# A change to a kernel

A Trainium2 kernel in raw Bass. Each change is traced through the code before it is run; then its result is given, and at the end why.

## The inputs

From the reference program:

~~~python
D_MODEL = 1024
BATCH = 1
SEQ = 128
DEPTH = 1
DEC_BATCH = 1
DEC_SEQ = 512
PAST_LEN = 128
GRID_W = 64
Q_BLOCK = 128
RMS_EPS = 1e-6
ROPE_THETA = 10000.0
N_MOD = 6
H_A = 8
KV_A = 2
HD_A = 128
H_B = 8
Q_LORA = 256
KV_LORA = 128
NOPE_B = 128
ROPE_B = 64
VD_B = 128
N_EXPERTS = 64
TOP_K = 8
N_GROUPS = 8
TOPK_GROUPS = 4
D_EXPERT = 256
D_SHARED = 256
ROUTED_SCALE = 2.5
EXPERT_BLOCK = 128
IN_SIZES = (H_A * HD_A, KV_A * HD_A, KV_A * HD_A, Q_LORA, KV_LORA, ROPE_B, D_MODEL, D_MODEL)
D_IN = H_A * HD_A + 2 * KV_A * HD_A + Q_LORA + KV_LORA + ROPE_B + 2 * D_MODEL
kernel_name = 'hybrid_gqa_mla_moe_diffusion_step'
~~~

The reference program's inputs, by name, type and shape:

~~~text
x_prompt: float32 [1, 128, 1024]
x_sample: float32 [1, 512, 1024]
c: float32 [1, 1024]
cache_gqa_k: float32 [1, 1, 2, 128, 128]
cache_gqa_v: float32 [1, 1, 2, 128, 128]
cache_mla_ckv: float32 [1, 1, 128, 128]
cache_mla_krope: float32 [1, 1, 128, 64]
c_ctx: float32 [1024]
w_mod: float32 [1, 1024, 6144]
b_mod: float32 [1, 6144]
norm1_g: float32 [1, 1024]
norm2_g: float32 [1, 1024]
w_in: float32 [1, 1024, 4032]
gqa_qn: float32 [1, 128]
gqa_kn: float32 [1, 128]
mla_qa_g: float32 [1, 256]
mla_kva_g: float32 [1, 128]
w_qb: float32 [1, 256, 1536]
w_kvb: float32 [1, 128, 2048]
mla_qn_nope: float32 [1, 128]
mla_qn_rope: float32 [1, 64]
mla_kn_nope: float32 [1, 128]
mla_kn_rope: float32 [1, 64]
w_oa: float32 [1, 1024, 1024]
w_ob: float32 [1, 1024, 1024]
w_out: float32 [1, 1024, 1024]
w_router: float32 [1, 1024, 64]
router_bias: float32 [1, 64]
w_e1: float32 [1, 64, 1024, 256]
w_e3: float32 [1, 64, 1024, 256]
w_e2: float32 [1, 64, 256, 1024]
w_s1: float32 [1, 1024, 256]
w_s3: float32 [1, 1024, 256]
w_s2: float32 [1, 256, 1024]
~~~

## The kernel

This version passes the check below. Parts that the changes do not touch are left out, as marked.

~~~python
from contextlib import ExitStack
import numpy as np
import concourse.bass as bass
from concourse import mybir
F32 = mybir.dt.float32
F32R = mybir.dt.float32r
I32 = mybir.dt.int32
ALU = mybir.AluOpType
ACT = mybir.ActivationFunctionType
AX_X = mybir.AxisListType.X
AX_XY = mybir.AxisListType.XY
P = 128
D = 1024
SEQ, LAT, PAST = 128, 512, 128
TOK = SEQ + LAT
NT = TOK // P
KT = D // P
# ... lines 18 to 21 left out
HA, KVA, HD = 8, 2, 128
# ... lines 23 to 25 left out
NE, TOPK, NG, TOPG = 64, 8, 8, 4
FE = 256
ROUTED_SCALE = 2.5
BIG = 1e30
OVF = TOK * TOPK // P
NBLK = NE + OVF
RING = 4
# ... lines 33 to 42 left out
    def at(self, off, *shape, rows=P):
        n = int(np.prod(shape))
        t, base = (self.tensors[0], 0) if off < self.border else (self.tensors[1], self.border)
        v = t[0:rows, off - base:off - base + n]
        if len(shape) == 2:
            v = v.rearrange("p (a b) -> p a b", a=shape[0])
        if len(shape) == 3:
            v = v.rearrange("p (a b c) -> p a b c", a=shape[0], b=shape[1])
        return v
# ... lines 52 to 55 left out
def build(nc, I, O, S, ctx):
    def sb(name, shape, dt=F32):
        return ctx.enter_context(nc.sbuf_tensor(name, shape, dt))
    def sem(name):
        return ctx.enter_context(nc.semaphore(name))
    M_H, M_OA, M_OB, M_R, M_SC, M_TB = 0, 5120, 10240, 15360, 31744, 40320
    M_END = M_TB + 9728
    mem_at = -(-nc.sbuf_base // 32) * 32
    mem = Mem(sb("mem_h", [P, M_OA]), sb("mem", [P, M_END - M_OA]), M_OA)
# ... lines 65 to 67 left out
    ident = sb("ident", [P, P])
    cols = sb("cols", [P, 84])
    modc = sb("modc", [P, 16, 2])
    small = sb("small", [P, 128])
    nhalf = sb("nhalf", [P, 16])
    psum = ctx.enter_context(nc.psum_tensor("psum", [P, 4096], F32))
    def bank(b, n=1):
        return psum[:, b * 512:(b + n) * 512]
# ... lines 76 to 115 left out
    rows = mem.at(M_SC + 5120, 128, rows=84)
# ... lines 117 to 127 left out
    class Chain:
        def __init__(self, eng, s, n=0):
            self.eng, self.s, self.n = eng, s, n
        def __call__(self, ins):
            self.n = self.n + 1
            ins.then_inc(self.s, 1)
            self.eng.wait_ge(self.s, self.n)
    with nc.Block() as block:
# ... lines 136 to 184 left out
        def _(act):
# ... lines 186 to 196 left out
            for t in range(NT):
                y = min(t, 1)
                act.wait_ge(s_xT, t + 1)
                for k in range(4, 8):
                    ins = act.activation(hT[:, k, t * P:(t + 1) * P],
# ... lines 202 to 205 left out
        def _(dve):
# ... lines 207 to 224 left out
            for t in range(NT):
                y = min(t, 1)
                dve.wait_ge(s_xT, t + 1)
                for k in range(4):
                    ins = dve.tensor_scalar(hT[:, k, t * P:(t + 1) * P],
# ... lines 230 to 332 left out
    with nc.Block() as block:
# ... lines 334 to 357 left out
        def _(pe):
# ... lines 359 to 376 left out
            def turn(i):
                pe.wait_ge(s_zn, i + 1)
                if i >= 2:
                    pe.wait_ge(s_ze, i - 1)
                    if remainder_of(i - 2):
                        pe.wait_ge(s_zl, remainder_of(i - 2))
                kind = CHUNKS[UNITS[i][0]][0]
                src = out_rows(i)
                for j in range({"q": 4, "kv": 2, "lat": 4}[kind]):
                    tr = pe.transpose(bank(4 + i % 2)[:, j * P:(j + 1) * P], src[:, j * P:(j + 1) * P], ident[:, :])
                tr.then_inc(s_zT, 1)
# ... lines 388 to 402 left out
        def _(act):
# ... lines 404 to 426 left out
            def untangle(i):
# ... lines 428 to 431 left out
                if kind == "q":
                    h = 4 * (c // 3)
                    ins = act.activation(qT[:, h:h + 4, t * P:(t + 1) * P], ps.rearrange("p (h t) -> p h t", h=4),
                                         ACT.Copy)
                elif kind == "kv":
                    ins = take_keys(ps, key_col(t))
                else:
# ... lines 439 to 441 left out
                    ins = take_latent(ps, key_col(t))
# ... lines 443 to 480 left out
        def _(dve):
# ... lines 482 to 486 left out
            def over(g, w):
# ... lines 488 to 493 left out
            def sums(i):
# ... lines 495 to 497 left out
                if kind == "lat":
                    for j, (a, w) in enumerate(((0, QL), (256, KVL), (384, ROPE))):
                        ins = dve.tensor_reduce(ss[:, j:j + 1], q[:, a:a + w], AX_X, ALU.add)
# ... lines 501 to 506 left out
            def apply(i):
# ... lines 508 to 532 left out
                for a, b in ((0, h), (h, 0)):
                    ins = dve.tensor_tensor(r3[:, :, a:a + h], n3[:, :, b:b + h],
# ... lines 535 to 537 left out
            def lows(ps, col, keys, rope):
                if keys:
                    ins = dve.tensor_tensor(kLoA[:, :, col:col + P], ps[:, 0:256].rearrange("p (g t) -> p g t", g=KVA),
                                            kHiA[:, :, col:col + P].bitcast(F32), ALU.subtract)
                if rope:
                    ins = dve.tensor_tensor(krLo[:, col:col + P], ps[:, 3 * P:4 * P],
# ... lines 544 to 599 left out
    def attend(kind, oT, q_of, k_of, v_of, at):
# ... lines 601 to 625 left out
        with nc.Block() as block:
# ... lines 627 to 814 left out
            else:
                @block.gpsimd
                def _(pool):
                    def split(h):
# ... lines 819 to 823 left out
                        pool.tensor_tensor(ql, qT[:, h, :], qh.bitcast(F32), ALU.subtract).then_inc(s["ql"], 1)
# ... lines 825 to 827 left out
                    def rotate(t):
                        def over(v, w):
# ... lines 830 to 841 left out
                        pool.tensor_tensor(rc, rn, over(CqB[:, t, :], ROPE), ALU.mult).then_inc(s["rx"], 1)
# ... lines 843 to 864 left out
            def _(dve):
# ... lines 866 to 876 left out
                def remainder(h):
# ... lines 878 to 880 left out
                    dve.scalar_tensor_tensor(out=two(ql), in0=pQ, scalar=qk_gain, in1=two(qh.bitcast(F32)),
                                             op0=ALU.mult, op1=ALU.subtract).then_inc(s["ql"], 1)
                def rope_remainder(h):
                    low = q_of(h)[2][ROPE:P, :]
                    dve.wait_ge(s["qe"], 2 * h)
                    dve.tensor_tensor(low, pZ[ROPE:P, 0:TOK], low.bitcast(F32), ALU.subtract).then_inc(s["ql"], 1)
                def row_sums(t):
                    dve.wait_ge(s["rq"], t + 1)
                    dve.tensor_reduce(rss, rsq, AX_X, ALU.add).then_inc(s["rd"], 1)
                    dve.wait_ge(s["rd"], t + 1)
                    dve.tensor_scalar(rss, rss, 1.0 / ROPE, EPS, ALU.mult, ALU.add).then_inc(s["rm"], 1)
                def maximum(n):
                    t = TILES[n][1]
                    dve.wait_ge(s["S"], n + 1)
# ... lines 895 to 964 left out
    with nc.Block() as block:
        @block.tensor
        def _(pe):
# ... lines 968 to 975 left out
            def turn(h):
                pe.wait_ge(sk["kn"], h + 1)
                if h:
                    pe.wait_ge(sk["e"], h)
                else:
                    pe.wait_ge(sk["q_ms"], 1)
                for kt in range(NK):
                    tr = pe.transpose(pKT[:, kt * P:(kt + 1) * P], kn[h % 2][:, kt * P:(kt + 1) * P], ident[:, :])
                tr.then_inc(sk["T"], 1)
# ... lines 985 to 1041 left out
        def _(dve):
# ... lines 1043 to 1048 left out
            def norm(h):
                dve.wait_ge(sk["rs"], h + 1)
                dve.wait_ge(sk["v"], h + 1)
                dve.tensor_tensor(kn[h % 2].rearrange("p (k d) -> p k d", k=NK), pKV[h % 2][:, :, 0:NOPE],
                                  krs[h % 2].unsqueeze(2).to_broadcast([P, NK, NOPE]), ALU.mult).then_inc(sk["kn"], 1)
# ... lines 1054 to 1059 left out
            dve.scalar_tensor_tensor(out=halved(qB[0][1]), in0=pQ0, scalar=qk_gain, in1=halved(qB[0][0].bitcast(F32)),
                                     op0=ALU.mult, op1=ALU.subtract).then_inc(sk["q_l"], 1)
# ... lines 1062 to 1086 left out
    HALF = TOK // 2
# ... lines 1088 to 1099 left out
    part = [mem.at(M_TB + 6784 + HALF * f, HALF) for f in range(2)]
# ... lines 1101 to 1104 left out
    with nc.Block() as block:
# ... lines 1106 to 1113 left out
        def _(sp):
            def load_mod(c, b):
                if not (isinstance(c, int) and c < 2):
                    sp.wait_ge(sg["ma"], c - 1)
                sp.dma_start(wmh[b], w_mod_v[:, :, bass.ds(c * MC + 2 * D, MC)]).then_inc(s_wmh[b], 16)
                sp.dma_start(brow[b][0:1, :], I["b_mod"][:, bass.ds(c * MC + 2 * D, MC)]).then_inc(s_wmh[b], 16)
            def load(phase, c, j, b):
# ... lines 1121 to 1126 left out
                for q, (w, o) in enumerate((((w_in_v, C_GA), (w_oa_v, 0)), ((w_in_v, C_GB), (w_ob_v, 0)))[phase]):
                    sp.dma_start(wraw[b][:, q], w[:, :, bass.ds(j * P + o, P)]).then_inc(s_mw[b], 16)
# ... lines 1129 to 1168 left out
        def _(act):
# ... lines 1170 to 1185 left out
            def store_mod(c, b):
                act.wait_ge(sg["mo"], c)
                act.dma_start(S["mod_rows"][:, bass.ds(c * MC - MC, MC)], mrow[1 - b]).then_inc(s_mrow[1 - b], 16)
            def do(phase, c, j, b, last=False):
# ... lines 1190 to 1200 left out
                for f in range(2):
                    ins = act.activation(sig[f], bank(4 * b + f)[:, 0:HALF], ACT.Sigmoid)
                ins.then_inc(sg["sig"], 1)
# ... lines 1204 to 1217 left out
        def _(pool):
            def weights_lo(phase, c, j, b):
                if isinstance(c, int) and c == 0:
                    return
                for q in range(2):
                    pool.wait_ge(sg["wh"], 2 * c + q - 1)
                    pool.tensor_tensor(wlo[b][:, q, :, :], wraw[b][:, q], whi[b][:, q, :, :].bitcast(F32),
                                       ALU.subtract).then_inc(sg["wl"], 1)
            over_chunks(pool, weights_lo)
        @block.vector
        def _(dve):
            def rows_lo(n, hi, lo, raw):
                for k in range(KT):
                    dve.wait_ge(sg["xh"], 8 * n + k + 1)
                    dve.tensor_tensor(lo[:, k, :], raw[:, k, :], hi[:, k, :].bitcast(F32), ALU.subtract).then_inc(sg["xl"], 1)
            def accumulate(c, b):
                dve.wait_ge(s_wmh[b], 16 * c + 32 - 16 * b)
                for k in range(KT):
                    for y in range(2):
                        if k:
                            dve.wait_ge(sg["mac"], 16 * c + 2 * k + y - 1)
                        ins = dve.scalar_tensor_tensor(out=macc[b][y], in0=wmh[b][:, k, :],
# ... lines 1240 to 1242 left out
                        ins.then_inc(sg["mac"], 1)
                dve.wait_ge(sg["mac"], 16 * c + 16)
                dve.sem_inc(sg["ma"], 1)
            def combine(phase, c, j, b):
# ... lines 1247 to 1253 left out
                for f in range(2):
# ... lines 1255 to 1258 left out
                    else:
                        dve.tensor_tensor(part[f], sig[f], y, ALU.mult).then_inc(sg["x"], 1)
                if phase == 1:
                    dve.wait_ge(sg["x"], 2 * c - 14)
                    for f in range(2):
                        m = mT[:, bass.ds(j, 1), f * HALF:(f + 1) * HALF].rearrange("p a t -> p (a t)")
                        dve.tensor_tensor(m, m, part[f], ALU.add).then_inc(sg["m"], 1)
# ... lines 1266 to 1271 left out
    h2T = hT
# ... lines 1273 to 1278 left out
    sc = mem.at(M_OB + 3584, NT, NE)
    RS1, RS2 = small[:, 0:1], small[:, 1:2]
    sel = mem.at(M_OB + 3904, NT, NE)
    wn = mem.at(M_OB + 4224, NT, NE)
    rsc = mem.at(M_OB + 4544, 576)
# ... lines 1284 to 1287 left out
    tri, ones = cst[:, 0:128], cst[:, 128:256]
    enum, gtri, pnum = cst[:, 256:320], cst[:, 320:384], cst[:, 384:385]
    triX, triI = cst[0:NE, 385:449], cst[0:NE, 449:513]
    recs = mem.at(M_SC + 8192, NT * TOPK, 4).bitcast(I32)
    kidx = mem.at(M_SC + 8352, NT * TOPK).bitcast(I32)
    tabs = mem.at(M_TB + 9288, NBLK + RING + 1, 4).bitcast(I32)
    SLOT = (1, 0, 3, 2)
    w13 = [mem.at(M_R + 6144 * SLOT[u], 2, KT, FE) for u in range(RING)]
    w2 = [mem.at(M_R + 6144 * SLOT[u] + 4096, 2, D) for u in range(RING)]
    gainb = mem.at(M_SC + 2048, D)
    SH = RING - 1
    s_cst = sem("s_cst")
    s_rec = sem("s_rec")
    s_tin = sem("s_tin")
    s_tz = sem("s_tz")
    s_shw = sem("s_shw")
    s_sel = sem("s_sel")
# ... lines 1305 to 1311 left out
    sr = {n: sem(f"s_r_{n}") for n in names}
    sh = {n: sem(f"s_sh_{n}") for n in ("h", "si", "g", "T", "te", "y", "ye")}
    def shared_up(pe, t, out):
        for k in range(KT):
            mm = pe.matmul(out.rearrange("p (a n) -> p a n", a=2), h2T[:, k, t * P:(t + 1) * P],
# ... lines 1317 to 1323 stand in the diff
        dve.wait_ge(sr["sc"], t + 1)
        chain(dve.tensor_tensor(bia, sc[:, t, :], rbias, ALU.add))
        for g in range(NG):
            ins = dve.max(gm8[:, g, :], bia[:, g * 8:g * 8 + 8])
        chain(ins)
        chain(dve.tensor_tensor(gs.unsqueeze(2), gm8[:, :, 0:1], gm8[:, :, 1:2], ALU.add))
        other = gs.unsqueeze(1).to_broadcast([P, NG, NG])
        own = gs.unsqueeze(2).to_broadcast([P, NG, NG])
        a, b = gA64.rearrange("p (a b) -> p a b", a=8), gB64.rearrange("p (a b) -> p a b", a=8)
        dve.tensor_tensor(a, other, own, ALU.is_gt)
        chain(dve.tensor_tensor(b, other, own, ALU.is_equal))
        chain(dve.tensor_tensor(b, b, gtri.rearrange("p (a b) -> p a b", a=8), ALU.mult))
        chain(dve.tensor_tensor(a, a, b, ALU.add))
        chain(dve.tensor_reduce(rank, a, AX_X, ALU.add))
        chain(dve.tensor_scalar(rank, rank, float(TOPG), None, ALU.is_lt))
# ... lines 1339 to 1341 left out
        chain(dve.tensor_tensor(mv, bv, rank.unsqueeze(2).to_broadcast([P, NG, 8]), ALU.mult))
        chain(dve.tensor_tensor(mv, mv, gs.unsqueeze(2).to_broadcast([P, NG, 8]), ALU.add))
        chain(dve.max(m8, msk))
        chain(dve.match_replace(rep, m8, msk, -2 * BIG))
        chain(dve.tensor_scalar(sel[:, t, :], rep, -1.5 * BIG, None, ALU.is_lt))
        dve.sem_inc(s_sel, 1)
        chain(dve.tensor_tensor(wn[:, t, :], sc[:, t, :], sel[:, t, :], ALU.mult))
        chain(dve.tensor_reduce(wsum, wn[:, t, :], AX_X, ALU.add))
        chain(dve.reciprocal(wsum, wsum))
        chain(dve.tensor_scalar(wn[:, t, :], wn[:, t, :], wsum, ROUTED_SCALE, ALU.mult, ALU.mult))
        select_chain[0] = chain.n
    with nc.Block() as block:
        @block.sync
        def _(sp):
# ... lines 1356 to 1358 left out
            for r, a in enumerate((2, 3, 6, 7, 4, 5, 0, 1)):
                row = S["mod_rows"][r % 2:r % 2 + 1, r // 2 * D:(r // 2 + 1) * D]
                sp.dma_start(modb[:, a, :], row.to_broadcast([P, D])).then_inc(s_modb, 16)
            sp.dma_start(gainb, I["norm2_g"].to_broadcast([P, D])).then_inc(s_modb, 16)
            sp.dma_start(xres[1], I["x_sample"][0, 0:P, :]).then_inc(s_xr[1], 16)
            sp.dma_start(wr, I["w_router"][0].rearrange("(k p) n -> p k n", p=P)).then_inc(s_wr, 16)
            sp.dma_start(rbias, I["router_bias"].to_broadcast([P, NE])).then_inc(s_rb, 16)
            sp.dma_start(cst[:, :], I["route_consts"]).then_inc(s_cst, 16)
            for a, n in enumerate(("w_s1", "w_s3")):
                sp.dma_start(w13[SH][:, a], I[n][0].rearrange("(k p) n -> p k n", p=P)).then_inc(s_shw, 16)
            sp.dma_start(w2[SH], I["w_s2"][0].rearrange("(f p) n -> p f n", p=P)).then_inc(s_shw, 16)
            sp.dma_start(recs[:, :, :], I["records"]).then_inc(s_rec, 16)
            sp.dma_start(tabs[:, 0:NBLK, :], I["empty_slots"]).then_inc(s_tz, 16)
            sp.wait_ge(s_tz, 16)
            sp.dma_start(S["slots"].rearrange("(p n) w -> p n w", n=NBLK), tabs[:, 0:NBLK, :]).then_inc(s_tin, 16)
            for t in range(NT):
                if t >= 1 and t + 1 < NT:
                    sp.wait_ge(sr["x"], 2 * t)
                    sp.dma_start(xres[(t + 1) % 2], I["x_sample"][0, t * P:(t + 1) * P, :])\
                      .then_inc(s_xr[(t + 1) % 2], 16)
                sp.wait_ge(sr["hp"], t + 1)
                sp.dma_start(S["h2"][t * P:(t + 1) * P, :], h2p).then_inc(s_hp, 16)
# ... lines 1381 to 1394 stand in the diff
                    pe.wait_ge(sr["teV"], t)
                    pe.wait_ge(sr["teA"], t)
                for k in range(KT):
                    tr = pe.transpose(bank(4, 2)[:, k * P:(k + 1) * P], h2[:, k * P:(k + 1) * P], ident[:, :])
                tr.then_inc(sr["T"], 1)
            def router(t):
# ... lines 1401 to 1405 left out
                    pe.wait_ge(sr["sc"], t)
                for k in range(KT):
                    mm = pe.matmul(bank(6)[:, t * NE:(t + 1) * NE], h2T[:, k, t * P:(t + 1) * P], wr[:, k, :],
                                   start=(k == 0), stop=(k == KT - 1))
# ... lines 1410 to 1420 stand in the diff
        def _(act):
            for t in range(NT):
                act.wait_ge(sr["x"], 2 * t + 2)
                if t >= 1:
# ... lines 1425 to 1431 left out
                act.activation(h2T[:, 4:8, t * P:(t + 1) * P], bank(5).rearrange("p (k t) -> p k t", k=4), ACT.Copy)\
# ... lines 1433 to 1435 left out
        @block.gpsimd
        def _(pool):
            for t in range(NT):
                pool.wait_ge(sr["sq"], t + 1)
# ... lines 1440 to 1458 stand in the diff
                                                 op0=ALU.add, op1=ALU.mult).then_inc(sr["c"], 1)
                    dve.wait_ge(sr["c"], 2)
                dve.wait_ge(sr["rs"], t + 1)
                if t >= 1:
                    dve.wait_ge(sr["T"], t)
                    dve.wait_ge(sr["hp"], t)
                dve.scalar_tensor_tensor(out=h2, in0=x1[:, t, :], scalar=RS2, in1=modb[:, 4 + y, :],
                                         op0=ALU.mult, op1=ALU.mult).then_inc(sr["h"], 1)
                dve.wait_ge(sr["h"], 2 * t + 1)
# ... lines 1468 to 1473 stand in the diff
            select(dve, NT - 2)
    g2b = modb[:, 0:2, :]
    ysh = mem.at(M_OA + 2048, NT, D)
    B0 = M_TB + 5120
# ... lines 1478 to 1509 stand in the diff
    w13_src = [I[n][0].rearrange("e (p k) n -> p e k n", k=KT) for n in ("w_e1", "w_e3")]
    w2_src = I["w_e2"][0].rearrange("e (p f) n -> p e f n", p=P)
    def load_w13(sp, n, u):
        for a in range(2):
            sp.dma_start(w13[u][:, a], w13_src[a][:, bass.ds(n, 1)].rearrange("p e k n -> p (e k) n"))\
              .then_inc(s_w13[u], 16)
    def load_w2(sp, n, u):
        sp.dma_start(w2[u], w2_src[:, bass.ds(n, 1)].rearrange("p e f n -> p (e f) n")).then_inc(s_w2[u], 16)
    xg = [mem.at(B0 + 768 + 1024 * b, D) for b in range(2)]
    yb = [mem.at(M_H + 4096, D), mem.at(B0 + 2816, D)]
    def halves(name, byte, *shape):
        return nc.alloc_sbuf_tensor_at(name, [P, *shape], F32R, offset=byte)
    wHi13 = [halves(f"e_whi13_{b}", mem_at + 4 * o, 2, KT, FE) for b, o in enumerate((M_H, M_OA + 2048))]
# ... lines 1523 to 1535 left out
    sums = [S["sums"], S["sums1"]]
    def wslot(tab, n, w):
        return tab[:, bass.ds(n, 1), w:w + 1].rearrange("p n w -> p (n w)")
    with nc.Block() as block:
        @block.sync
# ... lines 1541 to 1553 stand in the diff
            sp.wait_ge(sh["ye"], NT)
            sp.dma_start(S["sums"][(NT - 1) * P:NT * P, :], ysh[:, NT - 1, :]).then_inc(s_acc, 16)
        @block.tensor
        def _(pe):
            def turn(t):
                pe.wait_ge(sh["g"], t + 1)
# ... lines 1560 to 1565 stand in the diff
                    pe.wait_ge(sh["ye"], t)
                for c in range(2):
                    for f in range(2):
                        mm = pe.matmul(bank(2 + c), gT[:, f, :], w2[SH][:, f, c * 512:(c + 1) * 512],
# ... lines 1570 to 1600 stand in the diff
        @block.scalar
        def _(act):
            def silu(t):
                act.wait_ge(sh["h"], t + 1)
                act.activation(hs, up_bank(t)[:, 0:FE], ACT.Silu).then_inc(sh["si"], 1)
            silu(0)
            for t in range(NT):
                act.wait_ge(sh["T"], t + 1)
                act.activation(gT.rearrange("p f t -> p (f t)"), bank(1)[:, 0:256], ACT.Copy).then_inc(sh["te"], 1)
                if t + 1 < NT:
                    act.wait_ge(sh["g"], t + 1)
                    silu(t + 1)
                act.wait_ge(sh["y"], t + 1)
# ... lines 1614 to 1626 stand in the diff
            pool.wait_ge(s_acc0, 16 * NT)
            for n in range(2):
                pool.tensor_copy(gi[n][:, :], wslot(tabs, n, 0)).then_inc(se["gi"], 1)
                pool.wait_ge(se["gi"], n + 1)
                pool.indirect_dma_start(out=xg[n], out_offset=None, in_=S["h2"],
                                        in_offset=bass.IndirectOffsetOnAxis(ap=gi[n][:, 0:1], axis=0),
                                        bounds_check=TOK - 1, oob_is_err=False).then_inc(s_xg[n], 16)
        @block.vector
        def _(dve):
            def product(t):
                dve.wait_ge(sh["si"], t + 1)
# ... lines 1638 to 1695 stand in the diff
        LAST = NE // RING - 1
        def run(eng, step):
            for n in range(2 * RING):
                step(n, n // RING, n % RING, lambda k, n=n: None if n >= k else False)
            with eng.Fori(2, LAST) as i:
                for u in range(RING):
                    step(RING * i + u, i, u, lambda k: None)
            nb = eng.value_load(nblk[0:1, 0:1], min_val=NE, max_val=NBLK)
            for n in range(RING * LAST, NE):
                step(n, LAST, n % RING, lambda k, n=n: None if n - k < NE else n - k < nb)
            with eng.Fori(LAST + 1, NBLK // RING + 1) as i:
# ... lines 1707 to 1711 left out
        def due(eng, cond, what):
            if cond is None:
                what()
            elif cond is not False:
# ... lines 1716 to 1718 left out
        def _(sp):
# ... lines 1720 to 1723 left out
            def late(n, u):
                e = sp.value_load(ove[0:1, bass.ds(n - NE, 1)], min_val=0, max_val=NE - 1)
                sp.wait_ge(se["u"], n - RING + 1)
                load_w13(sp, e, u)
            step(SH, SH)
            load_w2(sp, SH, SH)
# ... lines 1730 to 1732 left out
            nb = sp.value_load(nblk[0:1, 0:1], min_val=NE, max_val=NBLK)
# ... lines 1734 to 1740 left out
        def _(pool):
# ... lines 1742 to 1745 left out
            def step(n, i, u, guard):
                first = isinstance(n, int)
                def gather():
# ... lines 1749 to 1755 left out
                    pool.indirect_dma_start(out=xg[b], out_offset=None, in_=S["h2"],
                                            in_offset=bass.IndirectOffsetOnAxis(ap=gi[b][:, 0:1], axis=0),
                                            bounds_check=TOK - 1, oob_is_err=False).then_inc(s_xg[b], 16)
                def scatter():
# ... lines 1760 to 1767 left out
                    pool.indirect_dma_start(out=sums[b], out_offset=bass.IndirectOffsetOnAxis(ap=si[b][:, 0:1], axis=0),
                                            in_=yb[b], in_offset=None, compute_op=ALU.add,
                                            bounds_check=TOK - 1, oob_is_err=False).then_inc(s_sc[b], 16)
# ... lines 1771 to 1776 left out
        def _(pe):
# ... lines 1778 to 1781 left out
            def step(n, i, u, guard):
# ... lines 1783 to 1787 left out
                def down():
                    v = (u - 2) % RING
                    pe.wait_ge(s_w2[v], 16 * (i + (u - 2) // RING + 1))
                    pe.wait_ge(se["te"], n - 1)
                    if not (isinstance(n, int) and n == 2):
                        pe.wait_ge(se["ye"], n - 2)
                    for c in range(2):
                        cs = slice(c * 512, (c + 1) * 512)
                        for f in range(2):
                            mm = pe.matmul(pY[:, cs], gT[:, f, :], w2[v][:, f, cs], start=(f == 0), stop=(f == 1))
                    mm.then_inc(se["y"], 1)
# ... lines 1799 to 1803 left out
                def up():
                    pe.wait_ge(se["xl"], 2 * n + 2)
                    pe.wait_ge(se["l13"], 2 * n + 2)
                    for k in range(KT):
                        mm = thrice(pH.rearrange("p (a n) -> p a n", a=2), xHi[:, k, :], xLo[:, k, :],
                                    wHi13[u % 2][:, :, k, :], wLo13[u][:, :, k, :], k == 0, k == KT - 1)
                    mm.then_inc(se["u"], 1)
# ... lines 1811 to 1816 left out
        def _(act):
            def hi_w13(n, i, u):
                act.wait_ge(s_w13[u], 32 * (i + 1))
                for a in range(2):
                    act.activation(wHi13[u % 2][:, a], w13[u][:, a], ACT.Copy).then_inc(se["h13"], 1)
# ... lines 1822 to 1864 left out
        def _(dve):
# ... lines 1866 to 1870 left out
            def step(n, i, u, guard):
                def take_x():
                    for h in range(2):
                        dve.wait_ge(se["xh"], 2 * n + h + 1)
                        dve.tensor_tensor(xLo[:, 4 * h:4 * h + 4, :].rearrange("p k t -> p (k t)"),
                                          pX[:, 512 * h:512 * (h + 1)],
                                          xHi[:, 4 * h:4 * h + 4, :].bitcast(F32).rearrange("p k t -> p (k t)"),
                                          ALU.subtract).then_inc(se["xl"], 1)
                def next_w13():
                    lo_w13(n + 1, (u + 1) % RING)
                def product():
                    dve.wait_ge(se["sl"], n + 1)
                    dve.tensor_tensor(gg.rearrange("p (f q) -> p q f", f=2), hs.rearrange("p (q f) -> p q f", f=2),
                                      pH[:, FE:2 * FE].rearrange("p (q f) -> p q f", f=2), ALU.mult)\
                       .then_inc(se["g"], 1)
# ... lines 1886 to 1919 left out
def rope_tables(width):
    t = np.arange(LAT)
    axis = width // 2
# ... lines 1923 to 1958 left out
def kernel(**inputs):
# ... lines 1960 to 1962 left out
    arrays, ins = {}, {}
    for name, a in [(n, inputs[n]) for n in _INS] + list(constants().items()):
        a = np.ascontiguousarray(a)
        arrays[f"in_{name}"] = a
        ins[name] = nc.dram_tensor(f"in_{name}", a.shape, mybir.dt.from_np(a.dtype), kind="ExternalInput").ap()
    outs = {n: nc.dram_tensor(f"out_{n}", s, F32, kind="ExternalOutput").ap() for n, s in _OUTS}
    scratch = {
        "mod_rows": nc.dram_tensor("mod_rows", [2, 4 * D], F32, kind="Internal").ap(),
        "h2": nc.dram_tensor("h2", [TOK, D], F32, kind="Internal").ap(),
        "slots": nc.dram_tensor("slots", [P * NBLK, 4], I32, kind="Internal").ap(),
        "sums": nc.dram_tensor("sums", [TOK, D], F32, kind="Internal").ap(),
        "sums1": nc.dram_tensor("sums1", [TOK, D], F32, kind="Internal").ap(),
# ... lines 1975 to 1978 left out
~~~

## The check

Each version is built for the chip and then run in the instruction-level simulator with its race detector on. The run must end, and the outputs must be finite and agree with the reference within bounds. A version can fail by a data race, a semaphore race, a deadlock, NaN or inf, wrong values, a read of memory that it has not written, or a refusal by the build. The simulator fills memory that was never written with NaN and refuses most reads of bytes that still belong to an earlier tile.

## Change 1, to the kernel above

~~~diff
--- before.py
+++ after.py
@@ -1317,7 +1317,96 @@
                            w13[SH][:, :, k, :], start=(k == 0), stop=(k == KT - 1))
         return mm
     def up_bank(t):
-        return bank(7 if t == 0 else 0)
+        return bank(2 if t == 0 else 0)
+    RT = M_SC + 7168
+    qv, isn, blkv, gsel = (mem.at(RT + NE * n, NE) for n in range(4))
+    eqb = mem.at(RT + 256, TOPK * NE)
+    diag = mem.at(RT + 256, 3, NE, rows=NE)
+    k8 = mem.at(RT + 768, NT, TOPK)
+    w8 = mem.at(RT + 808, NT, TOPK)
+    owner = mem.at(RT + 848, NE, rows=NE)
+    over = [small[0:NE, 4 + t:5 + t] for t in range(NT + 1)]
+    cur, flag, rank1, step1, mine = (small[0:NE, 10 + n:11 + n] for n in range(5))
+    pPos, pCnt, pRank = bank(7)[:, 0:NE], bank(7)[0:NE, NE:NE + 1], bank(7)[0:NE, NE + 2:NE + 3]
+    pBc = bank(7)[:, 128:128 + 3 * NE].rearrange("p (a e) -> p a e", a=3)
+    pOwn, pNb = bank(7)[0:1, 320:320 + NE], bank(7)[0:1, 384:385]
+    s_rv, s_pos, s_bcol, s_rank, s_diag, s_bc, s_own, s_er, s_k8, s_tsc = (
+        sem(n) for n in ("s_rv", "s_pos", "s_bcol", "s_rank", "s_diag", "s_bc", "s_own", "s_er", "s_k8", "s_tsc"))
+    route_chain = [0]
+    def place(pe, t):
+        pe.wait_ge(s_sel, t + 1)
+        if t:
+            pe.wait_ge(s_k8, 2 * t)
+        for a in range(t + 1):
+            mm = pe.matmul(pPos, tri if a == t else ones, sel[:, a, :], start=(a == 0), stop=(a == t))
+        if t:
+            for a in range(t + 1):
+                mm = pe.matmul(pCnt, sel[:, a, :], ones[:, 0:1], start=(a == 0), stop=(a == t))
+        mm.then_inc(s_pos, 1)
+    def ranks(pe, t):
+        pe.wait_ge(s_bcol, t)
+        pe.matmul(pRank, triX, flag, start=True, stop=False)
+        pe.matmul(pRank, ones[0:NE, 0:NE], over[t], start=False, stop=True).then_inc(s_rank, 1)
+    def spread(pe, t):
+        pe.wait_ge(s_diag, t)
+        pe.matmul(bank(7)[:, 128:128 + 3 * NE], ones[0:NE, :], diag.rearrange("p a e -> p (a e)"),
+                  start=True, stop=True).then_inc(s_bc, 1)
+    def blocks_of(dve, t):
+        chain = Chain(dve, s_rv, route_chain[0])
+        dve.wait_ge(s_pos, t + 1)
+        chain(dve.tensor_scalar(over[t + 1], pCnt, float(P), None, ALU.is_gt))
+        for a in range(2, t + 1):
+            chain(dve.scalar_tensor_tensor(out=over[t + 1], in0=pCnt, scalar=float(P * a), in1=over[t + 1],
+                                           op0=ALU.is_gt, op1=ALU.add))
+        dve.tensor_tensor(flag, over[t + 1], over[t], ALU.subtract).then_inc(s_bcol, 1)
+        route_chain[0] = chain.n
+    def new_blocks(dve, t):
+        chain = Chain(dve, s_rv, route_chain[0])
+        dve.wait_ge(s_rank, t)
+        dve.wait_ge(s_bcol, t)
+        chain(dve.tensor_scalar(rank1, pRank, 1.0, None, ALU.add))
+        chain(dve.scalar_tensor_tensor(out=step1, in0=rank1, scalar=float(NE - 1), in1=cur,
+                                       op0=ALU.add, op1=ALU.subtract))
+        for n, v in enumerate((over[t], cur, step1)):
+            ins = dve.tensor_scalar(diag[:, n, :], ident[0:NE, 0:NE], v, None, ALU.mult)
+        ins.then_inc(s_diag, 1)
+        chain(dve.tensor_scalar(mine, rank1, flag, -1.0, ALU.mult, ALU.add))
+        chain(dve.scalar_tensor_tensor(out=owner, in0=enum[0:NE, :], scalar=mine, in1=owner,
+                                       op0=ALU.is_equal, op1=ALU.add))
+        chain(dve.scalar_tensor_tensor(out=cur, in0=step1, scalar=flag, in1=cur, op0=ALU.mult, op1=ALU.add))
+        route_chain[0] = chain.n
+    def slots_of(dve, t):
+        chain = Chain(dve, s_rv, route_chain[0])
+        dve.wait_ge(s_pos, t + 1)
+        if t == 0:
+            dve.wait_ge(s_rec, 16)
+            chain(dve.scalar_tensor_tensor(out=gsel, in0=pPos, scalar=float(NBLK), in1=enum, op0=ALU.mult, op1=ALU.add))
+        else:
+            dve.wait_ge(s_bc, t)
+            chain(dve.tensor_copy(qv, pPos))
+            chain(dve.scalar_tensor_tensor(out=qv, in0=pBc[:, 0, :], scalar=-float(P), in1=qv, op0=ALU.mult, op1=ALU.add))
+            chain(dve.tensor_scalar(isn, qv, float(P), None, ALU.is_ge))
+            chain(dve.tensor_tensor(blkv, isn, pBc[:, 2, :], ALU.mult))
+            chain(dve.tensor_tensor(blkv, blkv, pBc[:, 1, :], ALU.add))
+            chain(dve.scalar_tensor_tensor(out=qv, in0=isn, scalar=-float(P), in1=qv, op0=ALU.mult, op1=ALU.add))
+            chain(dve.scalar_tensor_tensor(out=gsel, in0=qv, scalar=float(NBLK), in1=blkv, op0=ALU.mult, op1=ALU.add))
+        chain(dve.scalar_tensor_tensor(out=gsel, in0=gsel, scalar=1.0, in1=sel[:, t, :], op0=ALU.add, op1=ALU.mult))
+        chain(dve.max(k8[:, t, :], gsel))
+        e3 = eqb.rearrange("p (k e) -> p k e", k=TOPK)
+        chain(dve.tensor_tensor(e3, gsel.unsqueeze(1).to_broadcast([P, TOPK, NE]),
+                                k8[:, t, :].unsqueeze(2).to_broadcast([P, TOPK, NE]), ALU.is_equal))
+        chain(dve.tensor_tensor(e3, e3, wn[:, t, :].unsqueeze(1).to_broadcast([P, TOPK, NE]), ALU.mult))
+        chain(dve.tensor_reduce(w8[:, t, :], e3, AX_X, ALU.add))
+        dve.tensor_scalar(kidx[:, t * TOPK:(t + 1) * TOPK], k8[:, t, :], -1.0, None, ALU.add).then_inc(s_k8, 1)
+        dve.tensor_copy(recs[:, t * TOPK:(t + 1) * TOPK, 2:3].bitcast(F32), w8[:, t, :].unsqueeze(2)).then_inc(s_k8, 1)
+        route_chain[0] = chain.n
+    def scatter_slots(pool, t, part):
+        pool.wait_ge(s_tin, 16)
+        pool.wait_ge(s_k8, 2 * (t + 1))
+        for n in range(t * TOPK + part[0], t * TOPK + part[1]):
+            pool.indirect_dma_start(out=S["slots"], out_offset=bass.IndirectOffsetOnAxis(ap=kidx[:, n:n + 1], axis=0),
+                                    in_=recs[:, n, :], in_offset=None,
+                                    bounds_check=P * NBLK - 1, oob_is_err=False).then_inc(s_tsc, 16)
     select_chain = [0]
     def select(dve, t):
         chain = Chain(dve, s_rsel, select_chain[0])
@@ -1381,14 +1470,15 @@
         @block.tensor
         def _(pe):
             pe.wait_ge(s_wout, 16 * KT)
-            def out_proj(t):
-                if t >= 2:
+            def out_proj(t, half=None):
+                if t >= 2 and half != 1:
                     pe.wait_ge(sr["x"], 2 * (t - 2) + 2)
-                for c in range(2):
+                for c in range(2) if half is None else (half,):
                     for k in range(KT):
                         mm = pe.matmul(bank(2 * (t % 2) + c), mT[:, k, t * P:(t + 1) * P],
                                        wout[k][:, c * 512:(c + 1) * 512], start=(k == 0), stop=(k == KT - 1))
-                mm.then_inc(sr["a"], 1)
+                if half != 0:
+                    mm.then_inc(sr["a"], 1)
             def turn(t):
                 pe.wait_ge(sr["h"], 2 * (t + 1))
                 if t >= 1:
@@ -1410,11 +1500,19 @@
                 mm.then_inc(sr["lg"], 1)
             out_proj(0)
             for t in range(1, NT):
-                out_proj(t)
+                out_proj(t, 0)
+                if t >= 2:
+                    place(pe, t - 2)
+                out_proj(t, 1)
+                if t >= 3:
+                    ranks(pe, t - 2)
                 turn(t - 1)
                 router(t - 1)
+                if t >= 3:
+                    spread(pe, t - 2)
             pe.wait_ge(s_shw, 48)
-            shared_up(pe, 0, bank(7)).then_inc(sh["h"], 1)
+            pe.wait_ge(sr["x"], 2 * NT - 2)
+            shared_up(pe, 0, up_bank(0)).then_inc(sh["h"], 1)
             turn(NT - 1)
             router(NT - 1)
         @block.scalar
@@ -1440,19 +1538,35 @@
                 pool.tensor_scalar(RS1, RS1, 1.0 / D, EPS, ALU.mult, ALU.add).then_inc(sr["ms"], 1)
                 pool.wait_ge(sr["ms"], t + 1)
                 pool.tensor_tensor(RS2, RS1, nhalf[:, 0:1], ALU.pow).then_inc(sr["rs"], 1)
+                if t == 2:
+                    scatter_slots(pool, 0, (0, 4))
+                if t == 3:
+                    scatter_slots(pool, 0, (4, 8))
+                    scatter_slots(pool, 1, (0, 4))
+                if t == 4:
+                    scatter_slots(pool, 1, (4, 8))
         @block.vector
         def _(dve):
             dve.wait_ge(s_modb, 16 * 9)
             dve.wait_ge(s_rb, 16)
             dve.wait_ge(s_cst, 16)
+            chain = Chain(dve, s_rv, route_chain[0])
+            dve.memset(over[0], 0.0)
+            dve.memset(owner, 0.0)
+            chain(dve.tensor_copy(cur, pnum[0:NE, :]))
+            route_chain[0] = chain.n
             for t in range(NT):
                 y = min(t, 1)
+                if t >= 3:
+                    blocks_of(dve, t - 2)
                 dve.wait_ge(sr["a"], t + 1)
                 dve.wait_ge(s_xr[t % 2], 16 * (t // 2 + 1))
                 dve.tensor_tensor(x1[:, t, :], bank(2 * (t % 2), 2), modb[:, 2 + y, :], ALU.mult)\
                    .then_inc(sr["x"], 1)
                 dve.wait_ge(sr["x"], 2 * t + 1)
                 dve.tensor_tensor(x1[:, t, :], x1[:, t, :], xres[t % 2], ALU.add).then_inc(sr["x"], 1)
+                if t >= 3:
+                    new_blocks(dve, t - 2)
                 if t == 0:
                     for a in (4, 5):
                         dve.scalar_tensor_tensor(out=modb[:, a, :], in0=modb[:, a, :], scalar=1.0, in1=gainb,
@@ -1468,6 +1582,8 @@
                 dve.tensor_tensor(h2, h2, modb[:, 6 + y, :], ALU.add).then_inc(sr["h"], 1)
                 if 1 <= t < NT - 1:
                     select(dve, t - 1)
+                if t >= 2:
+                    slots_of(dve, t - 2)
                 dve.wait_ge(sr["T"], t + 1)
                 dve.tensor_copy(h2T[:, 0:4, t * P:(t + 1) * P], bank(4).rearrange("p (k t) -> p k t", k=4))\
                    .then_inc(sr["teV"], 1)
@@ -1478,32 +1594,9 @@
     hs = mem.at(B0, FE)
     gg = mem.at(B0 + 256, FE)
     gT = mem.at(B0 + 512, 2, P)
-    rt = mem.at(B0 + 768, 3392)
-    def rv(n, *shape):
-        off = n * 320
-        v = rt[:, off:off + int(np.prod(shape))]
-        return v.rearrange("p (a b) -> p a b", a=shape[0]) if len(shape) == 2 else v
-    posv, jv, gsel = (rv(n, NT, NE) for n in range(3))
-    ostart, oend = rt[:, 2880:2944], rt[:, 2944:3008]
-    k8 = rt[:, 3136:3176].rearrange("p (t k) -> p t k", k=8)
-    w8 = rt[:, 3176:3216].rearrange("p (t k) -> p t k", k=8)
-    oblk, oblkb = rt[0:NE, 3216:3217], rt[0:NE, 3220:3348]
-    ecol = rt[:, 3349:3350]
-    cnt = rt[0:NE, 3350:3351]
-    eqb = mem.at(M_OB + 2048, TOPK * NE)
     ove = sb("ove", [1, P], I32)
     nblk = sb("nblk", [1, 1], I32)
-    s_rv = sem("s_rv")
     s_acc = sem("s_acc")
-    s_pos = sem("s_pos")
-    s_cnt = sem("s_cnt")
-    s_ob = sem("s_ob")
-    s_os = sem("s_os")
-    s_ec = sem("s_ec")
-    s_er = sem("s_er")
-    s_ove = sem("s_ove")
-    s_k8 = sem("s_k8")
-    s_tsc = sem("s_tsc")
     s_tab = sem("s_tab")
     s_w13 = [sem(f"s_w13_{u}") for u in range(RING)]
     s_w2 = [sem(f"s_w2_{u}") for u in range(RING)]
@@ -1541,13 +1634,17 @@
         def _(sp):
             for u in range(SH):
                 load_w13(sp, u, u)
-                load_w2(sp, u, u)
+                if u < SH - 1:
+                    load_w2(sp, u, u)
             sp.wait_ge(s_zero, 1)
             for t in range(NT):
                 sp.dma_start(S["sums1"][t * P:(t + 1) * P, :], xg[1]).then_inc(s_acc0, 16)
             for t in range(NT - 1):
                 sp.wait_ge(sh["ye"], t + 1)
                 sp.dma_start(S["sums"][t * P:(t + 1) * P, :], ysh[:, t, :]).then_inc(s_acc, 16)
+            sp.wait_ge(s_k8, 2 * NT)
+            sp.wait_ge(s_er, 1)
+            load_w2(sp, SH - 1, SH - 1)
             sp.wait_ge(s_tsc, 16 * NT * TOPK)
             sp.dma_start(tabs[:, 0:NBLK, :], S["slots"].rearrange("(r a n) w -> a r n w", a=16, n=NBLK))\
               .then_inc(s_tab, 16)
@@ -1560,6 +1657,12 @@
                 for f in range(2):
                     tr = pe.transpose(bank(1)[:, f * P:(f + 1) * P], gg[:, f * P:(f + 1) * P], ident[:, :])
                 tr.then_inc(sh["T"], 1)
+            def up(t, k0, k1):
+                for k in range(k0, k1):
+                    mm = pe.matmul(up_bank(t).rearrange("p (a n) -> p a n", a=2), h2T[:, k, t * P:(t + 1) * P],
+                                   w13[SH][:, :, k, :], start=(k == 0), stop=(k == KT - 1))
+                if k1 == KT:
+                    mm.then_inc(sh["h"], 1)
             def down(t):
                 pe.wait_ge(sh["te"], t + 1)
                 if t >= 1:
@@ -1570,31 +1673,32 @@
                                        start=(f == 0), stop=(f == 1))
                 mm.then_inc(sh["y"], 1)
             pe.wait_ge(s_cst, 16)
-            def count(t):
-                return pe.matmul(bank(5)[0:NE, 0:1], sel[:, t, :], ones[:, 0:1], start=(t == 0), stop=(t == NT - 1))
-            def place(t, a):
-                return pe.matmul(bank(4)[:, t * NE:(t + 1) * NE], tri if a == t else ones, sel[:, a, :],
-                                 start=(a == 0), stop=(a == t))
-            pe.wait_ge(s_sel, NT - 1)
-            for t in range(NT):
-                for a in range(min(t + 1, NT - 1)):
-                    place(t, a)
-            for t in range(NT - 1):
-                count(t)
-            pe.wait_ge(s_sel, NT)
-            count(NT - 1).then_inc(s_cnt, 1)
-            mm = place(NT - 1, NT - 1)
-            mm.then_inc(s_pos, 1)
-            pe.wait_ge(s_ob, 1)
-            pe.matmul(bank(6)[:, 0:NE], oblkb, triX, start=True, stop=True)
-            pe.matmul(bank(6)[:, NE:2 * NE], oblkb, triI, start=True, stop=True).then_inc(s_os, 1)
+            place(pe, 3)
             turn(0)
-            for t in range(1, NT):
+            pe.wait_ge(sh["g"], 1)
+            up(1, 0, 2)
+            ranks(pe, 3)
+            up(1, 2, 4)
+            spread(pe, 3)
+            up(1, 4, KT)
+            down(0)
+            turn(1)
+            pe.wait_ge(sh["g"], 2)
+            place(pe, 4)
+            up(2, 0, 2)
+            ranks(pe, 4)
+            up(2, 2, 4)
+            spread(pe, 4)
+            up(2, 4, KT)
+            pe.wait_ge(s_own, 1)
+            pe.wait_ge(s_k8, 2 * NT)
+            pe.matmul(pOwn, pnum[0:NE, :], owner, start=True, stop=True)
+            pe.matmul(pNb, over[NT], ones[0:NE, 0:1], start=True, stop=True).then_inc(s_er, 1)
+            down(1)
+            turn(2)
+            for t in range(3, NT):
                 pe.wait_ge(sh["g"], t)
-                shared_up(pe, t, up_bank(t)).then_inc(sh["h"], 1)
-                if t == 2:
-                    pe.wait_ge(s_ec, 1)
-                    pe.matmul(bank(7)[0:1, 0:P], ecol, ident[:, :], start=True, stop=True).then_inc(s_er, 1)
+                up(t, 0, KT)
                 down(t - 1)
                 turn(t)
             down(NT - 1)
@@ -1614,13 +1718,8 @@
                 act.activation(ysh[:, t, :], bank(2, 2), ACT.Copy).then_inc(sh["ye"], 1)
         @block.gpsimd
         def _(pool):
-            pool.wait_ge(s_tin, 16)
-            for n in range(NT * TOPK):
-                if n % TOPK == 0:
-                    pool.wait_ge(s_k8, 2 * (n // TOPK + 1))
-                pool.indirect_dma_start(out=S["slots"], out_offset=bass.IndirectOffsetOnAxis(ap=kidx[:, n:n + 1], axis=0),
-                                        in_=recs[:, n, :], in_offset=None,
-                                        bounds_check=P * NBLK - 1, oob_is_err=False).then_inc(s_tsc, 16)
+            for t in range(2, NT):
+                scatter_slots(pool, t, (0, TOPK))
             pool.wait_ge(s_tab, 16)
             pool.wait_ge(s_hp, 16 * NT)
             pool.wait_ge(se["z"], 1)
@@ -1638,58 +1737,23 @@
                 if t >= 1:
                     dve.wait_ge(sh["T"], t)
                 dve.tensor_tensor(gg, hs, up_bank(t)[:, FE:2 * FE], ALU.mult).then_inc(sh["g"], 1)
-            chain = Chain(dve, s_rv)
             dve.memset(xg[1], 0.0).then_inc(s_zero, 1)
+            product(0)
+            blocks_of(dve, 3)
             dve.wait_ge(s_hp, 16 * NT)
             select(dve, NT - 1)
-            product(0)
-            dve.wait_ge(s_cnt, 1)
-            chain(dve.tensor_copy(cnt, bank(5)[0:NE, 0:1]))
-            chain(dve.tensor_scalar(oblk, cnt, float(P), None, ALU.is_gt))
-            for a in range(2, NT):
-                chain(dve.scalar_tensor_tensor(out=oblk, in0=cnt, scalar=float(P * a), in1=oblk,
-                                               op0=ALU.is_gt, op1=ALU.add))
-            dve.tensor_scalar(oblkb, ones[0:NE, :], oblk, None, ALU.mult).then_inc(s_ob, 1)
-            dve.wait_ge(s_pos, 1)
-            chain(dve.tensor_copy(posv, bank(4)[:, 0:NT * NE].rearrange("p (t e) -> p t e", t=NT)))
-            chain(dve.tensor_scalar(jv, posv, float(P), None, ALU.is_ge))
-            for a in range(2, NT):
-                chain(dve.scalar_tensor_tensor(out=jv, in0=posv, scalar=float(P * a), in1=jv,
-                                               op0=ALU.is_ge, op1=ALU.add))
-            chain(dve.scalar_tensor_tensor(out=posv, in0=jv, scalar=-float(P), in1=posv, op0=ALU.mult, op1=ALU.add))
-            dve.wait_ge(s_os, 1)
-            chain(dve.tensor_copy(rt[:, 2880:3008], bank(6)[:, 0:2 * NE]))
-            chain(dve.tensor_tensor(ostart, ostart, enum, ALU.subtract))
-            chain(dve.tensor_scalar(ostart, ostart, float(NE - 1), None, ALU.add))
-            chain(dve.tensor_tensor(gsel, jv, ostart.unsqueeze(1).to_broadcast([P, NT, NE]), ALU.add))
-            chain(dve.tensor_scalar(jv, jv, 1.0, None, ALU.is_ge))
-            chain(dve.tensor_tensor(gsel, gsel, jv, ALU.mult))
-            chain(dve.tensor_tensor(gsel, gsel, enum.unsqueeze(1).to_broadcast([P, NT, NE]), ALU.add))
-            chain(dve.scalar_tensor_tensor(out=gsel, in0=posv, scalar=float(NBLK), in1=gsel,
-                                           op0=ALU.mult, op1=ALU.add))
-            chain(dve.scalar_tensor_tensor(out=gsel, in0=gsel, scalar=1.0, in1=sel, op0=ALU.add, op1=ALU.mult))
-            dve.wait_ge(s_rec, 16)
-            for t in range(NT):
-                chain(dve.max(k8[:, t, :], gsel[:, t, :]))
-                e3 = eqb.rearrange("p (k e) -> p k e", k=TOPK)
-                chain(dve.tensor_tensor(e3, gsel[:, t, :].unsqueeze(1).to_broadcast([P, TOPK, NE]),
-                                        k8[:, t, :].unsqueeze(2).to_broadcast([P, TOPK, NE]), ALU.is_equal))
-                chain(dve.tensor_tensor(e3, e3, wn[:, t, :].unsqueeze(1).to_broadcast([P, TOPK, NE]), ALU.mult))
-                chain(dve.tensor_reduce(w8[:, t, :], e3, AX_X, ALU.add))
-                dve.tensor_scalar(kidx[:, t * TOPK:(t + 1) * TOPK], k8[:, t, :], -1.0, None, ALU.add)\
-                   .then_inc(s_k8, 1)
-                dve.tensor_copy(recs[:, t * TOPK:(t + 1) * TOPK, 2:3].bitcast(F32), w8[:, t, :].unsqueeze(2))\
-                   .then_inc(s_k8, 1)
-                if t == 0:
-                    product(1)
-                    chain(dve.tensor_scalar(eqb[:, 0:NE], oend, pnum, None, ALU.is_le))
-                    chain(dve.tensor_reduce(ecol, eqb[:, 0:NE], AX_X, ALU.add))
-                    dve.tensor_scalar(ecol, ecol, float(NE - 1), None, ALU.min).then_inc(s_ec, 1)
-                    chain(dve.tensor_scalar(nblk[:, :], oend[0:1, NE - 1:NE], float(NE), None, ALU.add))
-            dve.wait_ge(s_k8, 2 * NT)
+            new_blocks(dve, 3)
+            slots_of(dve, 3)
+            product(1)
+            blocks_of(dve, 4)
+            new_blocks(dve, 4)
+            dve.sem_inc(s_own, 1)
+            slots_of(dve, 4)
             dve.memset(xg[0], 0.0).then_inc(se["z"], 1)
+            chain = Chain(dve, s_rv, route_chain[0])
             dve.wait_ge(s_er, 1)
-            chain(dve.tensor_copy(ove[:, :], bank(7)[0:1, 0:P]))
+            chain(dve.tensor_copy(ove[:, 0:NE], pOwn))
+            chain(dve.tensor_scalar(nblk[:, :], pNb, float(NE), None, ALU.add))
             for t in range(2, NT):
                 product(t)
     with nc.Block() as block:
~~~

### Trace

1. The diff, in order.
- Setup: `up_bank(0)` moves from bank 7 to bank 2. Routing scratch goes to `RT = M_SC + 7168`. `over[t]` are columns 4..9 of `small`, and `cur, flag, rank1, step1, mine` are columns 10..14. Bank 7 holds `pPos` 0:64, `pCnt` 64, `pRank` 66, `pBc` 128:320, `pOwn` 320:384 and `pNb` 384. Ten semaphores are named. The helpers are `place`, `ranks`, `spread` (PE), `blocks_of`, `new_blocks`, `slots_of` (DVE) and `scatter_slots` (Pool).
- PE, router block: `out_proj` is split in halves. `place(t-2)`, `ranks(t-2)` and `spread(t-2)` are woven in, and a wait on `sr["x"]` precedes `shared_up`.
- Pool, router block: scatters for tiles 0 and 1.
- DVE, router block: memsets, then `blocks_of`, `new_blocks` and `slots_of`.
- Old `rt` scratch and its semaphores go.
- SP, next block: `load_w2` of slot 2 is delayed behind `s_k8` and `s_er`.
- PE, next block: tiles 3 and 4 are placed between pieces of `up`.
- Pool and DVE, next block: the remaining tiles, `ove` and `nblk`.

2. Scratch sizes. `gsel` ends at RT+256, `eqb` at RT+768, `k8` at RT+808, `w8` at RT+848, and `owner` at RT+912 = M_SC+8080. `recs` starts at M_SC+8192, so these do not meet. `diag` (192 words) shares RT+256 with `eqb`. `spread` reads `diag`, and `slots_of(t)` waits `s_bc` for `t` before writing `eqb`, so that reuse is ordered. `w2[2]` (M_SC+6144 to M_SC+8192) covers this scratch too, and its load is the one delayed behind `s_k8` and `s_er`; other users of M_SC+7168 may be in omitted lines.

3. Bank 2 for the first shared tile. `out_proj(3)` writes banks 2 and 3, and DVE reads them in the tile-3 multiply that raises `sr["x"]` to 7. `pe.wait_ge(sr["x"], 2 * NT - 2)` is 8, which is past that. `out_proj(4)` uses banks 0 and 1. `down(0)` rewrites bank 2 only after `sh["te"]` reaches 1, which follows `sh["g"]` at 1, and `product(0)` raises that after its read. Closed.

4. Can PE write bank 7 while DVE reads it? The Trainium skill's PSUM page makes a simultaneous access by two engines to one bank and quadrant an error.
- `place(t)` for t above 0 waits `s_k8` at 2t, after `slots_of(t-1)` has done its bank reads.
- `ranks(t)` waits `s_bcol` at t, after the chained reads of `pCnt`.
- `spread(t)` waits `s_diag` at t, issued after `rank1` was chained.

These alternate cleanly. A later `start=True` clears only the written-bits, not the data, so `pPos` survives `pCnt`, `pRank` and `pBc`; each accumulation group finishes before the next one in the bank starts. Closed.

5. First trips of the router block.
- PE t=1: `out_proj(1,0)`, `out_proj(1,1)`, `turn(0)` (T=1), `router(0)`.
- DVE t=0 ends with `dve.wait_ge(sr["T"], t + 1)`, needing T=1. Met.
- DVE t=1 reaches `select(0)`, which makes `s_sel`=1, then waits T≥2.
- PE t=2: `out_proj(2,0)`, then `place(0)` waits `s_sel`≥1 (met) and gives `s_pos`=1. `out_proj(2,1)` and `turn(1)` follow, giving T=2, then `router(1)`. `ranks` and `spread` are skipped since `t >= 3` is false. DVE leaves t=1.

6. DVE t=2. `blocks_of` is skipped. The multiply and add run, then h reaches 6. `select(1)` gives `s_sel`=2, and its `sr["sc"]`≥2 comes from `router(1)`. `slots_of(0)` waits `s_pos`≥1 (met) and gives `s_k8`=2. Then `dve.wait_ge(sr["T"], t + 1)` needs T≥3. The only printed increment of `sr["T"]` is `tr.then_inc(sr["T"], 1)` at the end of `turn`, one per call, so T=3 means `turn(2)`.

7. PE t=3, in program order:
- `out_proj(3,0)` waits x≥4. Met.
- `place(1)` waits `s_sel`≥2 and `s_k8`≥2. Both are met from step 6. `s_pos`=2.
- `out_proj(3,1)` raises `sr["a"]` to 4.
- `ranks(pe, 1)` executes `pe.wait_ge(s_bcol, 1)`.
- Only after that comes `turn(t - 1)`, which is `turn(2)`.

8. Who raises `s_bcol` to 1? Its only increment is in `blocks_of`: `dve.tensor_tensor(flag, over[t + 1], over[t], ALU.subtract).then_inc(s_bcol, 1)`. The first call is `if t >= 3: blocks_of(dve, t - 2)`, at the head of DVE iteration 3. DVE is still in iteration 2, waiting for T≥3.

9. Could either side get past? DVE's wait comes before its `teV` copy in the t=2 body, and `blocks_of(1)` lies after it in the same stream. PE's `ranks(1)` wait precedes the transposes of `turn(2)` in its stream. The architecture page of the Trainium skill gives each engine one instruction stream and program counter, synchronised through semaphores. The TensorE look-ahead moves only weight loads ahead of matmuls; it neither skips a wait nor issues the transposes that carry the T increment. So PE waits for `s_bcol`=1 from DVE iteration 3, and DVE waits for T=3 from PE code behind that wait. The cycle is closed on every schedule.

10. Does Pool, ACT or SP break it? Pool's `scatter_slots(pool, 0, (0, 4))` needs `s_k8`≥2, met, and raises only `s_tsc`. None of their printed lines increments `s_bcol` or `sr["T"]`, and the T count is fixed by the passing waits `sr["T"], t` before `h2` is rewritten. No help there.

11. A second place: `over`. The memset covers `over[0]`, yet the first `blocks_of(1)` reads `over[1]`, `ranks(1)` multiplies `over[1]`, and `diag` takes `over[1]`. `blocks_of(1)` writes `over[2]`; no printed line of the new code writes `over[1]`, column 5 of `small`. Its content depends on omitted uses of `small`. That would give stale block ranks or a read of unwritten memory, but all these reads come after the T≥3 wait, so they are never reached.

12. Next block. PE `place(3)` needs `s_sel`≥4 and `s_k8`≥6, both produced in the router block. `ranks(3)` needs `blocks_of(3)`, which DVE issues after `product(0)` without needing later PE work. `new_blocks(3)`, `spread(3)` and `slots_of(3)` then alternate. `s_own` comes before `slots_of(4)`, whose `s_k8` total of 10 PE awaits before `pOwn`. No cycle appears there, so the interleaving fault is confined to the router block.

13. Weighing. The certain fault met first is the two-engine wait of steps 6 to 9: PE at `s_bcol`≥1, DVE at `sr["T"]`≥3. The unset `over[1]` is second and lies behind it. Before the stall, the printed accesses to bank 7, bank 2 and the scratch are ordered. The forecast is a hang in the router block, with PE in iteration 3 and DVE in iteration 2.

Verdict before the run: it deadlocks (chance of passing: 2 in 100).

### Result

The version deadlocked.

~~~text
DeadlockException: Deadlock detected!
simulate(): machine quiescent with 20 timeline(s) still parked — deadlock:
  Core 0: PE waits for DVE, DVE waits for PE.
  The program has branches, so an instruction said to be still to come may never run.
  Core 0: PE is stuck at I-7594 (Matmult, kernel.py:1348): s_bcol (Sem203) is 0 and must be >= 1. DVE I-7992 (TensorTensor, kernel.py:1361) would add 1, but comes 2 instructions afte
~~~

## Trying a fix

Steps 6 to 9 found it: PE I-7594 (line 1348) is the `pRank` matmul of `ranks(pe, 1)`; DVE I-7992 (line 1361) writes `flag` in `blocks_of(dve, 1)`. The message is cut after "2 instructions afte". Step 11's unwritten `over[1]` is mended too: `over[0]` is never read.

~~~diff
--- before.py
+++ after.py
@@ -1505,9 +1505,8 @@
                     place(pe, t - 2)
                 out_proj(t, 1)
-                if t >= 3:
-                    ranks(pe, t - 2)
                 turn(t - 1)
                 router(t - 1)
                 if t >= 3:
+                    ranks(pe, t - 2)
                     spread(pe, t - 2)
             pe.wait_ge(s_shw, 48)
@@ -1552,5 +1551,5 @@
             dve.wait_ge(s_cst, 16)
             chain = Chain(dve, s_rv, route_chain[0])
-            dve.memset(over[0], 0.0)
+            dve.memset(over[1], 0.0)
             dve.memset(owner, 0.0)
             chain(dve.tensor_copy(cur, pnum[0:NE, :]))
~~~

`turn(t - 1)` now raises `sr["T"]` before PE waits for `s_bcol`, so DVE can leave iteration t-1 and run `blocks_of(t - 2)`. `place(t - 2)` stays ahead, so its `s_pos` wait is met, and `new_blocks` needs only `ranks`. Zero is right for `over[1]`, since one tile holds at most 128 tokens per expert. The remaining risk is scratch or `small` columns shared with left-out lines. Chance of passing: 85 in 100.

The patched version passed the check.

The pass confirms that the cycle is gone and that no other fault shows in the check; the patched version was not run on a chip. The patch cures the fault. It gives up placing `turn(t - 1)` and `router(t - 1)` between `ranks(t - 2)` and `spread(t - 2)`, and keeps the rest; `blocks_of(t - 2)` may still run beside `router(t - 1)`. The `over[1]` memset was not tested alone. "`new_blocks` needs only `ranks`" is too narrow: it also waits for `s_bcol`, which DVE raises itself.

## Why change 1 failed

A wait can be met only if its increment does not stand behind a wait for something that the waiting engine issues later. This follows from the code and the Trainium skill's architecture page: each engine runs its own stream and synchronises only through semaphores. Before the change the block exchange stood after the router loop, so no wait of that exchange came ahead of a `turn` in the router block.

The second fault has its own rule: a running value needs its start value in the column that is read first.

A chip would hang too, since the hang page names unsatisfiable waits as a cause (not run).

The trace in hindsight. The forecast was right, by the real cause. Steps 7 to 9 decided it and hold, and the message confirms the PE side.

Step 6 rests on left-out lines where it takes `sr["sc"]` at 2 to follow from `router(1)`, and step 2 leaves other users of the scratch open. The result fits step 6, since DVE had passed `select(1)`.

The second fault is step 11's `over[1]`: it is read, and no printed line writes it; what it would hold depends on left-out lines. The failing run never reached it, and the patched version sets that column to zero, so no run shows what it would have done alone.

To carry over. When steps of a two-engine exchange are woven into software-pipelined loops, write both streams out for the first trip on which each new wait is active, and check that its increment does not sit behind a wait for something the waiting engine issues later.
